# A change to a kernel

A Trainium2 kernel in raw Bass. Each change is traced through the code before it is run; then its result is given, and at the end why.

## The inputs

From the reference program:

~~~python
D_MODEL = 1024
BATCH = 1
SEQ = 2048
DEPTH = 1
GDN_HEAD_DIM = 128
GDN_WIDTH = D_MODEL // 2
GDN_HEADS = GDN_WIDTH // GDN_HEAD_DIM
GDN_CONV = 4
CHUNK = 64
SC_WIDTH = D_MODEL - GDN_WIDTH
SC_GROUPS = 8
SC_CONV = 3
MIX_WIDTH = GDN_WIDTH + SC_WIDTH
IN_COLS = 4 * GDN_WIDTH + 2 * GDN_HEADS + 3 * SC_WIDTH
N_MEM = 256
XATTN_HEADS = 4
XATTN_HEAD_DIM = D_MODEL // XATTN_HEADS
D_FF = ((8 * D_MODEL + 3 * 256 - 1) // (3 * 256)) * 256
EPS = 1e-6
kernel_name = "hybrid_gdn_shortconv_memxattn_block"
_drawn_inputs = setup_inputs
def setup_inputs(seed: int = 0) -> dict:
    key = jax.random.key(seed)
    ks = jax.random.split(key, 24)
    f32 = jnp.float32
    L = DEPTH
    def dense(k, fan_in, shape):
        return jax.random.normal(k, shape, f32) * (fan_in ** -0.5)
    def gain(k, n):
        return 1.0 + 0.02 * jax.random.normal(k, (L, n), f32)
    dt = jnp.exp(jax.random.uniform(ks[5], (L, GDN_HEADS), f32, np.log(1e-3), np.log(1e-1)))
    return {
        "x": jax.random.normal(ks[0], (BATCH, SEQ, D_MODEL), f32),
        "mem": jax.random.normal(ks[1], (BATCH, N_MEM, D_MODEL), f32),
        "norm_mix_g": gain(ks[2], D_MODEL),
        "w_in": dense(ks[3], D_MODEL, (L, D_MODEL, IN_COLS)),
        "conv_qkv_w": dense(ks[4], GDN_CONV, (L, GDN_CONV, 3 * GDN_WIDTH)),
        "a_log": jnp.log(jax.random.uniform(ks[6], (L, GDN_HEADS), f32, 1.0, 16.0)),
        "dt_bias": dt + jnp.log(-jnp.expm1(-dt)),
        "gdn_norm_g": gain(ks[7], GDN_HEAD_DIM),
        "conv_sc_w": dense(ks[8], SC_CONV, (L, SC_CONV, SC_WIDTH)),
        "sc_norm_g": gain(ks[9], SC_WIDTH),
        "w_out": dense(ks[10], MIX_WIDTH, (L, MIX_WIDTH, D_MODEL)),
        "norm_x_g": gain(ks[11], D_MODEL),
        "norm_mem_g": gain(ks[12], D_MODEL),
        "w_xq": dense(ks[13], D_MODEL, (L, D_MODEL, D_MODEL)),
        "w_xk": dense(ks[14], D_MODEL, (L, D_MODEL, D_MODEL)),
        "w_xv": dense(ks[15], D_MODEL, (L, D_MODEL, D_MODEL)),
        "w_xo": dense(ks[16], D_MODEL, (L, D_MODEL, D_MODEL)),
        "norm_ffn_g": gain(ks[17], D_MODEL),
        "w_gate": dense(ks[18], D_MODEL, (L, D_MODEL, D_FF)),
        "w_up": dense(ks[19], D_MODEL, (L, D_MODEL, D_FF)),
        "w_down": dense(ks[20], D_FF, (L, D_FF, D_MODEL)),
        "norm_final_g": 1.0 + 0.02 * jax.random.normal(ks[21], (D_MODEL,), f32),
    }
def setup_inputs(seed=0):
    import zlib
    import numpy as np
    out = dict(_drawn_inputs(seed))
    spreads = {}
    factors = {'gdn_norm_g': 7.845,
     'sc_norm_g': 4.825,
     'norm_x_g': 8.0,
     'norm_mem_g': 8.0,
     'norm_ffn_g': 4.748,
     'norm_final_g': 2.747}
    for name, (base, spread) in spreads.items():
        noise = np.random.default_rng([zlib.crc32(name.encode()), seed]).standard_normal(out[name].shape)
        drawn = base * np.exp(spread * noise) if base else spread * noise
        out[name] = __import__('jax').numpy.asarray(drawn.astype(out[name].dtype))
    for name, factor in factors.items():
        out[name] = (out[name] * factor).astype(out[name].dtype)
    return out
~~~

## The kernel

This version passes the check below. Parts that the changes do not touch are left out, as marked.

~~~python
import concourse.bass as bass
from concourse import mybir
from contextlib import ExitStack
f32 = mybir.dt.float32
f32r = mybir.dt.float32r
ACT = mybir.ActivationFunctionType
ALU = mybir.AluOpType
AX = mybir.AxisListType
P = 128
SEQ = 2048
D = 1024
KT = D // P
HALF = 1024
NHALF = SEQ // HALF
TT = HALF // P
# ... lines 16 to 77 left out
def block_kernel(nc, x, mem, w_units, w_ab, conv_w, sc_w, a_log, dt_bias, gdn_g, sc_g,
                 g_mix, g_mem, g_x, g_ffn, g_fin, out):
    ctx = ExitStack()
    with ctx:
# ... lines 82 to 228 left out
        PS = ctx.enter_context(nc.psum_tensor("PS", [P, 8, 512], f32))
# ... lines 230 to 235 left out
        S = {}
# ... lines 237 to 248 left out
        sems("gct_ready gc_stored ldg ld0 ld1 ldz0 ldz1 sq_ready sqh_ready sql_ready rln_ready rn_ready gu_ready diff_ready egb_ready relu_ready "
             "dec_ready decm_ready am0_ready am_ready kqn_ready qdec_ready kbg_ready "
             "kdec_ready vb_ready a_ready attn_ready x_ready xe_ready t_ready ym_ready wt_ready vnew_ready "
             "s_ready osq_ready ossum_ready ost_ready oln_ready oy_ready ostep on_ready oo_ready "
             "o_stored")
# ... lines 254 to 261 left out
        def bank(b, n=1):
# ... lines 263 to 524 left out
        def load_mix(act, half, kk):
            act.dma_start((mix_first if kk < 2 else mixraw)[:, kk % 2, :],
                          mix_d[(kk + KT // 2) % KT, :, bass.ds(half * HALF, HALF)])\
                .then_inc(S[f"mix_in{kk % 2}"], 16)
# ... lines 529 to 579 left out
        def store_o(act, half, m):
            act.wait_ge(S["oo_ready"], half * TT + m + 1)
            act.dma_start(mix_d[0:NH, :, bass.ds(half * HALF + m * P, P)]
                          .rearrange("h p t -> p h t"), oo[:, :, :]).then_inc(S["o_stored"], 16)
# ... lines 584 to 586 left out
        def sc_rms(act, R, c, b=2):
# ... lines 588 to 804 left out
        def part_hi(act, half, j, s, k, first=False):
# ... lines 806 to 850 left out
        def gates_dve(dve, half, late):
# ... lines 852 to 875 left out
            dve.wait_ge(S["oo_ready"], half * TT)
# ... lines 877 to 893 left out
            step("sp", lambda: dve.scalar_tensor_tensor(flat(g["t3"]), flat(g["t0"]), 0.0,
                                                        flat(g["t3"]), ALU.max, ALU.add))
# ... lines 896 to 963 left out
        def output_o(dve, n, m, par):
            dve.wait_ge(S["ont_full"], n + 1)
            dve.wait_ge(S["o_stored"], n * 16)
            dve.wait_ge(S[f"ldz{par}"], (n - par) * 8 + 16)
            dve.scalar_tensor_tensor(hflat(oo[:, :, :]), bank(7), gdng[:, 0:1],
                                     hflat(zz[:, par, :, :]), ALU.mult, ALU.mult)\
                .then_inc(S["oo_ready"], 1)
# ... lines 971 to 993 left out
        def sc_y_product(dve, R, c):
            dve.wait_ge(S[f"sc_step{c}"], R * 3 + 3)
            dve.wait_ge(S[f"sc_full{c}"], R * 3 + 3)
            dve.wait_ge(S["y_stored"], R * 32)
            dve.tensor_tensor(sc_y[:, c, :], sc_acc[:, c, :], bank(c), ALU.mult)\
                .then_inc(S[f"scy_ready{c}"], 1)
# ... lines 1000 to 1007 left out
            differences(dve, half, 0, 0, True)
            normalise(dve, half * TT, 0)
        def chunk_dve(dve, half, m, par, j, first, last):
            n = half * TT + m
            R = half * 4 + j
            A = dec[par]
            gram = bank(5, 2).rearrange("p b (h s t) -> p b h s t", h=2, s=2)
            two = lambda t: t.rearrange("p (b h) t -> p b h t", b=2)
            for step in STEPS:
                l = int(step[1]) if step[0] in "yx" else 0
                if step == "gram":
                    if not first:
                        output_scale(dve, n - 1)
                    dve.wait_ge(S["gram_full"], n + 1)
                    dve.wait_ge(S["decm_ready"], n * 3 + 3)
                    dve.tensor_tensor(two(am0[:, :, :]), gram[:, :, :, 0, :], two(am0[:, :, :]),
                                      ALU.mult).then_inc(S["am0_ready"], 1)
                    dve.tensor_tensor(two(A[:, 0, :, :]), gram[:, :, :, 0, :], two(A[:, 0, :, :]),
                                      ALU.mult).then_inc(S["a_ready"], 1)
                if step == "a1t":
                    dve.wait_ge(S["vt_full"], n + 1)
                    dve.wait_ge(S["vn_full"], n)
                    dve.tensor_tensor(vb[:, :, :], r4(bank(3)), gate("beta", m), ALU.mult)\
                        .then_inc(S["vb_ready"], 1)
                    dve.wait_ge(S["a1t_full"], n + 1)
                    dve.tensor_tensor(Xm[:, :, :], over_heads(ident[:, :]), r4(bank(2)),
                                      ALU.subtract).then_inc(S["x_ready"], 1)
                    even_columns(dve, n, 1)
                    if not first:
                        outputs_scaled(dve, n - 1)
                    if par == 1:
                        sc_u_product(dve, R, 0)
                    elif not first:
                        sc_y_product(dve, R - 1, 1)
                if step == "y1":
                    dve.tensor_tensor(two(A[:, 1, :, :]), gram[:, :, :, 1, :], two(A[:, 1, :, :]),
                                      ALU.mult).then_inc(S["attn_ready"], 1)
                if step[0] == "x":
                    dve.wait_ge(S["xy_full"], n * 6 + l)
                    dve.wait_ge(S["x_ready"], n * LEVELS + l)
                    dve.tensor_tensor(
                        odd_blocks(Xm[:, :, :], l), odd_blocks(Xm[:, :, :], l),
                        bank(4)[:, 0:NH * P // 2].rearrange("p (m c) -> p m c", c=1 << l),
                        ALU.subtract).then_inc(S["x_ready"], 1)
                    if l < LEVELS - 1:
                        even_columns(dve, n, l + 1)
                if step == "x1":
                    dve.wait_ge(S["kt_full"], n + 1)
                    dve.wait_ge(S["w_full"], n)
                    dve.tensor_tensor(kbg[:, :, :], r4(bank(7)), gate("nbeg", m), ALU.mult)\
                        .then_inc(S["kbg_ready"], 1)
                    if par == 0 and not first:
                        sc_normalise(dve, R - 1, j - 1, 0)
                if step == "x2":
                    dve.wait_ge(S["kv_full"], n)
                    dve.tensor_tensor(kdec[:, :, :], r4(bank(7)), gate("fdec", m), ALU.mult)\
                        .then_inc(S["kdec_ready"], 1)
                    if par == 1:
                        sc_u_product(dve, R, 1)
                if step == "x3" and not first:
                    output_o(dve, n - 1, m - 1, 1 - par)
                if step == "x4":
                    if not last:
                        differences(dve, half, m + 1, 1 - par, False)
                    if par == 0 and not first:
                        sc_normalise(dve, R - 1, j - 1, 1)
                if par == 1 and step in ("x1", "x3", "x4"):
                    sc_tap(dve, R, j, 0, {"x1": 0, "x3": 1, "x4": 2}[step])
                if par == 1 and step == "x5":
                    sc_tap(dve, R, j, 1, 0)
                    sc_tap(dve, R, j, 1, 1)
                if par == 1 and step == "x6":
                    sc_tap(dve, R, j, 1, 2)
                    dve.tensor_copy(sc_halo[:, bass.ds(j, 1), :].rearrange("p n k -> p (n k)"),
                                    sc_u[:, HALF:HALF + 2]).then_inc(S["sc_halo_out"], 1)
                if par == 0 and step == "y6":
                    dve.wait_ge(S["sc_halo_out"], R)
                    dve.tensor_copy(sc_u[:, 0:2], sc_halo[:, bass.ds(j, 1), :]
                                    .rearrange("p n k -> p (n k)")).then_inc(S["sc_halo_in"], 1)
                if step == "x6" and par == 1:
# ... lines 1088 to 1093 stand in the diff
                        .then_inc(S["ossum_ready"], 1)
                    dve.wait_ge(S["ossum_ready"], n + 1)
                    dve.tensor_scalar(ost["t"][:, :], ost["ss"][:, :], 1.0 / HD, EPS, ALU.mult,
                                      ALU.add).then_inc(S["ost_ready"], 1)
                    dve.wait_ge(S["kv_full"], n + 1)
                    dve.wait_ge(S["s_ready"], n * 4)
                    for hh in range(NH):
                        dve.scalar_tensor_tensor(
                            state[:, hh, :], state[:, hh, :],
                            G["elast"][:, bass.ds(m, 1), hh:hh + 1].rearrange("p n h -> p (n h)"),
                            r4(bank(3))[:, hh, :], ALU.mult, ALU.add).then_inc(S["s_ready"], 1)
# ... lines 1105 to 1111 stand in the diff
            sc_normalise(dve, R, 3, 1)
            output_o(dve, n, TT - 1, 1)
        def prep_lo(dve, item):
            src, hi, lo = prep_halves(item)
            if item[0] == "p":
                i = int(item[1:])
                dve.wait_ge(S["pr_full"], PREP[item] + 1)
                dve.wait_ge(S[f"pr_stored{i % 4}"], i // 4 * 16)
                dve.tensor_copy(hi[:, CH:D], src[:, CH:D]).then_inc(S["pr_lo"], 1)
            else:
                dve.wait_ge(S["pr_hi"], PREP[item] + 1)
                dve.tensor_tensor(lo, src, hi.bitcast(f32), ALU.subtract).then_inc(S["pr_lo"], 1)
        def att_max(dve, half, hp, t):
            q = tile_no(half, hp, t)
            par = t % 2
            dve.wait_ge(S["s_full"], q + 1)
            if t >= 2:
                dve.wait_ge(S["p_exp"], q - 1)
            dve.tensor_reduce(smx[:, par, 2, :], bank(par).rearrange("p (e s) -> p e s", e=2),
                              AX.X, ALU.max).then_inc(S["mx_step"], 1)
            dve.wait_ge(S["mx_step"], q + 1)
            dve.tensor_scalar(smx[:, par, 0, :], smx[:, par, 2, :], -XD ** -0.5, None, ALU.mult)\
                .then_inc(S["mx_ready"], 1)
        def att_scale(dve, half, hp, t):
            q = tile_no(half, hp, t)
            par = t % 2
            dve.wait_ge(S["p_exp"], q + 1)
            dve.reciprocal(smx[:, par, 3, :], smx[:, par, 1, :]).then_inc(S["rs_ready"], 1)
            dve.wait_ge(S["rs_ready"], q + 1)
            dve.tensor_tensor(pp[:, par, :, :], pp[:, par, :, :],
                              smx[:, par, 3, :].unsqueeze(2).broadcast_to([P, 2, N_MEM]), ALU.mult)\
                .then_inc(S["p_ready"], 1)
        def att_pt_lo(dve, half, hp, t):
            dve.wait_ge(S["pt_hi"], tile_no(half, hp, t) + 1)
            dve.tensor_tensor(flat(pt_lo[:, t % 3, :, :]), bank(2 + t % 2),
                              flat(pt_hi[:, t % 3, :, :]).bitcast(f32), ALU.subtract)\
                .then_inc(S["pt_lo"], 1)
        def group_lo(dve, half, g):
            hi, lo = group_halves(g)
            dve.wait_ge(S["tr_hi"], group_tr_hi(half, g))
            dve.tensor_tensor(lo, group_out(g), hi.bitcast(f32), ALU.subtract)\
                .then_inc(S[f"tr_lo{g % 2}"], 1)
        def x_sum(dve, half, name):
            kind, p = name.split(".")[0], int(name.split(".")[1])
            def done(other):
                g = GROUPS.index((other, p))
                dve.wait_ge(S[f"tr_full{g % 2}"], group_count(half, g) + 1)
            def made(other):
                dve.wait_ge(S["combined"], combs(half, f"{other}.{p}"))
            left, right = h[:, p, :], h[:, p + 4, :]
            if kind == "t1":
                done("b11")
                dve.wait_ge(S["xn_ready"], norm_no(half, 2, p + 4) + 1)
                dst, a, b = left[:, 0:CH], right[:, 0:CH], left[:, 0:CH]
            elif kind == "t3":
                made("t1")
                dst, a, b = right[:, 0:CH], right[:, CH:D], right[:, 0:CH]
            elif kind == "t2":
                done("b22")
                made("t3")
                dst, a, b = right[:, CH:D], right[:, CH:D], left[:, 0:CH]
            else:
                done("b21")
                made("t2")
                dst, a, b = left[:, CH:D], left[:, CH:D], right[:, CH:D]
            dve.tensor_tensor(dst, a, b, ALU.subtract).then_inc(S["combined"], 1)
        def weight_sums(dve, half, j, s, first=False):
            g, u = gu_raw[s]
            cols = [slice(0, CH), slice(CH, D)]
            dve.wait_ge(S[f"raw_ready{s}"], gu_loads(half, j, s))
            ops = [("s1", u[:, cols[0]], u[:, cols[1]], ALU.add),
                   ("s2", sums["s1"][:, :], g[:, cols[0]], ALU.subtract),
                   ("s4", g[:, cols[1]], sums["s2"][:, :], ALU.subtract),
                   ("s3", g[:, cols[0]], u[:, cols[0]], ALU.subtract)]
            for i, (n, a, b, op) in enumerate(ops):
                k = [p[0] for p in PRODUCTS].index(n)
                if first:
                    if i in (1, 2):
                        dve.wait_ge(S["combined"], combs(half, f"w.{i}"))
                else:
# ... lines 1192 to 1239 left out
        def sc_sums(pe, R, c, b=2):
# ... lines 1241 to 1244 left out
        def chunk_step_pe(pe, half, m, par, j, step, first, last):
# ... lines 1246 to 1253 left out
            if step == "gram":
# ... lines 1255 to 1265 left out
                pe.wait_ge(S["s_ready"], n * 4)
# ... lines 1267 to 1306 left out
            if step == "w":
                pe.wait_ge(S["x_ready"], (n + 1) * LEVELS)
                pe.wait_ge(S["kbg_ready"], n + 1)
                if last:
                    pe.wait_ge(S["oo_ready"], n)
# ... lines 1312 to 1317 left out
            if step == "v":
                pe.wait_ge(S["ym_ready"], (n + 1) * 12)
                pe.wait_ge(S["wt_ready"], n + 1)
                pe.wait_ge(S["s_ready"], n * 4)
# ... lines 1322 to 1345 left out
            if step == "x5" and not last:
                if first:
                    pe.wait_ge(S["kdec_ready"], n + 1)
                else:
                    pe.wait_ge(S["oo_ready"], n)
# ... lines 1351 to 1382 left out
        def att_out(pe, half, hp, t):
            rp = half * ROW_PASSES + R_ATT + hp
            if t == 0:
                pe.wait_ge(S["w_lo_ready"], unit(half, U_ATT) + hp * 8 + 8)
            pe.wait_ge(S["pt_lo"], tile_no(half, hp, t) + 1)
            pe.wait_ge(S[f"row_out{t % 2}"], rp * 4 + t // 2)
            for nh in range(2):
                ns = slice(nh * CH, (nh + 1) * CH)
                out_ap = PS[:, 4 + 2 * (t % 2) + nh, :]
                for kt in range(4):
                    nc.tensor.matmul(out_ap, pt_hi[:, t % 3, kt, :], vw_part(0, kt)[:, ns],
                                     start=kt == 0, stop=False)
                    nc.tensor.matmul(out_ap, pt_hi[:, t % 3, kt, :], vw_part(1, kt)[:, ns],
                                     start=False, stop=False)
                    last = nc.tensor.matmul(out_ap, pt_lo[:, t % 3, kt, :], vw_part(0, kt)[:, ns],
                                            start=False, stop=kt == 3)
            last.then_inc(S[f"row_full{t % 2}"], 1)
        def att_pe(pe, half, hp, first, group):
            for i in range(TT + 3):
                if first <= i < TT:
                    att_scores(pe, half, hp, i)
                if 2 <= i < TT + 2:
                    att_transposes(pe, half, hp, i - 2)
                if i >= 3:
                    att_out(pe, half, hp, i - 3)
                if group is not None and TT - 1 <= i < TT + 2:
                    for g in (range(0, 2), range(2, 6), range(6, 9))[i - TT + 1]:
                        group(g)
        block = ctx.enter_context(nc.Block())
        @block.sync
        def _(sp):
            def load_unit(n, source, slot):
                if not isinstance(n, int) or n >= 2:
                    sp.wait_ge(S["w_lo_ready"], n - 1)
                sp.dma_start(raw[slot][:, :], w_units[bass.ds(source, 1), :, :]
                             .rearrange("n p c -> p (n c)")).then_inc(S[f"raw_ready{slot}"], 16)
            def load_att(half, i):
                n = unit(half, U_ATT + i)
                sp.wait_ge(S["w_lo_ready"], n - 1)
                sp.dma_start(raw[i % 2][:, :], att_d[att_unit(i), :, :])\
                    .then_inc(S[f"raw_ready{i % 2}"], 16)
            def load_gain(g, before):
                sp.wait_ge(S["xn_ready"], before)
                sp.dma_start(gain[:, :], g[0:1, :].broadcast_to([P, D])).then_inc(S["gain_in"], 16)
            for dst, src in ((mem_in[:, :, :], mem.rearrange("(t p) c -> p t c", p=P)), (cw[:, :, :, :], conv_w), (scw[:, :, :], sc_w), (scg[:, :, :], sc_g),
                             (gdng[:, :], gdn_g),
                             (nega[:, :], a_log[0:1, :].broadcast_to([P, NH])),
                             (dtb[:, :], dt_bias[0:1, :].broadcast_to([P, NH]))):
                sp.dma_start(dst, src).then_inc(S["const_in"], 16)
            sp.dma_start(gain[:, :], g_mem[0:1, :].broadcast_to([P, D])).then_inc(S["gain_in"], 16)
            sp.wait_ge(S["const_made"], 9)
            sp.dma_start(raw[2][:, 0:KT * 8], w_ab).then_inc(S["const_in"], 16)
            def load_x(half, k):
                    sp.wait_ge(S["xn_ready"], half * (norm_no(0, 3, 2 * k + 1) + 1))
                    sp.dma_start(h[:, 2 * k:2 * k + 2, :], x[half * TT + 2 * k:half * TT + 2 * k + 2, :, :]
                                 .rearrange("n p c -> p n c")).then_inc(S[f"h_in{k}"], 16)
                    if k == 1:
                        sp.wait_ge(S["row_full1"], half * ROW_PASSES * 4)
                        sp.dma_start(gain_mix[:, :], g_mix[0:1, :].broadcast_to([P, D]))\
                            .then_inc(S["gain_in"], 16)
            for n in range(4 * KT):
                source = n if n < 2 * KT else SRC_ATT + (n % KT) // 2 * 4 + n % 2 + (2 if n >= 3 * KT else 0)
                if KT <= n < KT + 4:
                    load_x(0, n - KT)
                if 4 <= n < 2 * KT + 4:
                    sp.wait_ge(S["w_lo_ready"], n - 3)
                elif 2 * KT + 4 <= n < 3 * KT + 4:
                    sp.wait_ge(S["pr_full"], PREP[f"t{n - 4 - 2 * KT}"] + 1)
                elif n >= 4:
                    sp.wait_ge(S["w_lo_ready"], n - 3 - KT)
                sp.dma_start(prep_raw[n % 4][:, :], w_units[source, :, :])\
                    .then_inc(S[PREP_RAW[n % 4]], 16)
            for half in range(NHALF):
                if half > 0:
                    for k in range(TT // 2):
                        load_x(half, k)
                with sp.Fori(0, NH) as j:
                    for u in range(4):
                        load_unit(unit(half, U_QKVZ + j * 4 + u), SRC_QKVZ + j * 4 + u, u % 2)
                load_gain(g_x, norm_no(half, 1, 0))
# ... lines 1463 to 1480 stand in the diff
                    if i == 10:
                        load_gain(g_ffn, norm_no(half, 2, 0))
                    load_att(half, i)
                def load_units(dst, sem, first):
                    for i in range(2):
                        sp.dma_start(dst[i][:, :], w_units[bass.ds(first + i, 1), :, :]
                                     .rearrange("n p c -> p (n c)")).then_inc(sem, 16)
                def load_gu(j, s):
                    load_units(gu_raw[s], S[f"raw_ready{s}"], SRC_FFN + j * 6 + 2 * s)
                def load_down(j, s):
                    load_units(gu_raw[s], S[f"raw_ready{s}"], SRC_FFN + (j * 2 + s) * 6 + 4)
                def store_a(j, s):
                    made, row = of_f(half, j, s, 2, 2), bass.ds(j * 2 + s, 1)
                    sp.wait_ge(S["a_made"], made)
                    for i, c in enumerate((0, 2)):
                        sp.dma_start(a_d[row, :, i * CH:(i + 1) * CH]
                                     .rearrange("n p c -> p (n c)"), copied[s][c][:, :])\
                            .then_inc(S[f"a_stored{s}"], 16)
                def load_mid(j, s):
                    stored = 32 * (half * NPAIR + j * 2 + s + 1)
                    rows = [bass.ds((j * 2 + s) * 2 + i, 1) for i in range(2)]
                    for i in range(2):
                        sp.wait_ge(S[f"a_stored{i}"], stored)
                        sp.dma_start(mid_raw[s][i][:, :],
                                     a_d[rows[i], :, :].rearrange("n p c -> p (n c)"))\
                            .then_inc(S[f"raw_ready{s}"], 16)
                def load_h(k):
                    sp.dma_start(h[:, 2 * k:2 * k + 2, :],
                                 h_d[2 * k:2 * k + 2, :, :].rearrange("n p c -> p n c"))\
                        .then_inc(S[f"h_in{k}"], 16)
                sp.wait_ge(S["w_lo_ready"], unit(half, U_ATT + ATT_UNITS))
                for par in range(2):
                    sp.wait_ge(S[f"tr_full{par}"], transposed(half, 2))
                load_gu(0, 1)
                for t in range(TT):
                    if t == 4:
                        sp.wait_ge(S["ss_ready"], norm_no(half, 2, 3) + 1)
                        load_gu(0, 0)
                    sp.wait_ge(S[f"row_out{t % 2}"],
                               (half * ROW_PASSES + R_ATT + 1) * 4 + t // 2 + 1)
                    if t % 2 == 1:
                        sp.wait_ge(S[f"h_in{t // 2}"], h_loads(half, 3))
                    sp.dma_start(h_d[t, :, :], h[:, t, :]).then_inc(S[f"h_in{t // 2}"], 16)
                with sp.Fori(0, NPAIR - 1) as j:
                    for s in range(2):
                        split = part_no(half, j, s, SPLITS - 1) + 1
                        unit_no = SRC_FFN + (j + 1) * 6 + 2 * s
                        sp.wait_ge(S["w_lo_ready"], split)
                        load_units(gu_raw[s], S[f"raw_ready{s}"], unit_no)
                        store_a(j, s)
                last = NPAIR - 1
                sp.wait_ge(S["w_lo_ready"], part_no(half, last, 0, 5) + 1)
                sp.wait_ge(S["combined"], sums_made(half, last, 0, 4))
                load_down(0, 0)
                load_h(1)
                sp.wait_ge(S["w_lo_ready"], part_no(half, last, 1, SPLITS - 1) + 1)
                sp.wait_ge(S["raw_ready0"], down_loads(half, 0, 0) - 32)
                load_mid(0, 0)
                store_a(last, 0)
                sp.wait_ge(S["combined"], sums_made(half, last, 1, 4))
                load_down(0, 1)
                sp.wait_ge(S["prod_full"], prods(half, last, 1, 1))
                load_mid(0, 1)
                sp.wait_ge(S["a_stored0"], 32 * (half + 1) * NPAIR)
                load_h(2)
                sp.wait_ge(S["prod_full"], prods(half, last, 1, SPLITS - 1))
                load_h(0)
                store_a(last, 1)
                sp.wait_ge(S["a_stored1"], 32 * (half + 1) * NPAIR)
                load_h(3)
                with sp.Fori(0, NPAIR // 2 - 1) as j:
                    for s in range(2):
                        split, unit_no = down_no(half, j, s, 3) + 1, SRC_FFN + (j * 2 + 2 + s) * 6 + 4
                        sp.wait_ge(S["w_lo_ready"], split)
                        load_units(gu_raw[s], S[f"raw_ready{s}"], unit_no)
                        load_mid(j + 1, s)
                sp.wait_ge(S["w_lo_ready"], down_no(half, NPAIR // 2 - 1, 0, 3) + 1)
                load_down(NPAIR // 2, 0)
                load_mid(NPAIR // 2, 0)
                load_gain(g_fin, norm_no(half, 3, 0))
# ... lines 1561 to 1684 left out
        def _(act):
# ... lines 1686 to 1772 left out
            for half in range(NHALF):
                act.preload_act_table_set("natural_log_exp_and_others")
                norm_act(half, 0, lambda t: act.wait_ge(S[f"h_in{t // 2}"], h_loads(half, 1)))
# ... lines 1776 to 1817 left out
                for i in range(KT // 2):
# ... lines 1819 to 1824 left out
                    if i == 0:
                        act.wait_ge(S["oo_ready"], (half + 1) * TT)
                        act.wait_ge(S["y_stored"], (half + 1) * 16 * 8)
                        act.wait_ge(S["o_stored"], (half + 1) * 16 * TT)
# ... lines 1829 to 1870 left out
        def _(dve):
# ... lines 1872 to 1910 left out
            for half in range(NHALF):
# ... lines 1912 to 1934 left out
                def first_add(t):
                    if t % 2 == 0:
                        dve.wait_ge(S[f"h_in{t // 2}"], h_loads(half, 2))
# ... lines 1938 to 1956 left out
                def x_norm_tile(t):
                    dve.wait_ge(S[f"h_in{t // 2}"], h_loads(half, 3 + t % 2))
# ... lines 1959 to 2008 left out
                with dve.Fori(0, NPAIR - 1) as j:
                    for t in range(TT):
                        dve.wait_ge(S[f"h_in{t // 2}"], h_loads(half, 5))
# ... lines 2012 to 2015 left out
        def _(pe):
# ... lines 2017 to 2213 left out
            for half in range(NHALF):
# ... lines 2215 to 2224 left out
                        pe.wait_ge(S[f"tr_lo{par}"], transposed(half, 0) + 2 + 2 * c)
                    for k in range(KT):
                        ks = slice(k * 8, k * 8 + P)
                        cs = slice(c * CH, (c + 1) * CH)
                        last = three(PS[:, c, :], wab_hi[:, ks], wab_lo[:, ks],
                                     act_hi[:, k, cs], act_lo[:, k, cs], k == 0, k == KT - 1)
                    last.then_inc(S[f"ab_full{c}"], 1)
                pe.wait_ge(S["ab_out"], (half + 1) * 2)
                for t in range(TT):
                    last = nc.tensor.transpose(PS[:, 6 + t // 4, t % 4 * P:(t % 4 + 1) * P],
                                               ab_t[:, t * P:(t + 1) * P], ident[:, :])
                last.then_inc(S["abt_full"], 1)
                with pe.Fori(0, NH) as j:
                    R = half * NH + j
                    for u in range(4):
                        n = unit(half, U_QKVZ + j * 4 + u)
                        pe.wait_ge(S["w_lo_ready"], n + 1)
                        for c in range(NCH):
                            g = u * 2 + c
                            b = g % 4
                            if g >= 4:
                                pe.wait_ge(S[f"qkvz_out{b}"], CONV_OUT[g - 4] + R * CONV_OUT_PER[b])
                            else:
                                pe.wait_ge(S["stage_ready"], R * 8)
                                pe.wait_ge(S[f"qkvz_out{b}"], R * CONV_OUT_PER[b])
                            for k in range(KT):
                                last = col_slice(PS[:, b, :], u, c, k)
                            last.then_inc(S[f"qkvz_full{b}"], 1)
                pe.wait_ge(S["stage_ready"], (half + 1) * NH * 8)
                for b in range(4):
                    pe.wait_ge(S[f"qkvz_out{b}"], (half + 1) * NH * CONV_OUT_PER[b])
                pe.wait_ge(S["gate_step_dve"], half * GATE_DVE + GD["g"])
                nc.tensor.matmul(PS[:, 7, 0:TT * NH], upto[:, :], flat(G["g"][:, :, :]),
                                 start=True, stop=True)
                nc.tensor.matmul(PS[:, 7, TT * NH:2 * TT * NH], ones[:, :], flat(G["g"][:, :, :]),
                                 start=True, stop=True).then_inc(S["gate_gc_full"], 1)
                def chunk_pe(m, par, j, first, last):
                    R = half * 4 + j
                    n_u = unit(half, U_MIX + j * 3)
                    done = par * CHUNK_SLICES
                    for step, fill in zip(STEPS, FILL_FIRST if first else FILL_LAST if last else FILL):
                        chunk_step_pe(pe, half, m, par, j, step, first, last)
                        for s in range(done, done + fill):
                            u, c, k = s // (NCH * KT), s // KT % NCH, s % KT
                            if k == 0:
                                if c == 0:
                                    pe.wait_ge(S["w_lo_ready"], n_u + u + 1)
                                if u == 0:
                                    pe.wait_ge(S[f"scy_ready{c}"], R)
                                elif u == 1:
                                    pe.wait_ge(S["c_out"], R * 2 + c + 1)
                                else:
                                    pe.wait_ge(S["u_ready"], R * 2 + c + 1)
                            product = col_slice(PS[:, c, :], u, c, k)
                            if k == KT - 1:
                                product.then_inc(S[f"sc_full{c}"], 1)
                        done += fill
                pe.wait_ge(S["gate_step_dve"], half * GATE_DVE + GD["gl"])
                nc.tensor.transpose(PS[0:TT * NH, 7, 64:64 + P], flat(G["gc"][:, :, :]), ident[:, :])\
                    .then_inc(S["gate_gc_full"], 1)
                chunk_pe(0, 0, 0, True, False)
                with pe.Fori(0, 3) as j:
                    chunk_pe(j * 2 + 1, 1, j, False, False)
                    chunk_pe(j * 2 + 2, 0, j + 1, False, False)
                chunk_pe(TT - 1, 1, 3, False, True)
                n = half * TT + TT - 1
                def outputs_left():
                    pe.wait_ge(S["attn_ready"], n + 1)
                    sc_sums(pe, half * 4 + 3, 1, 6)
                    pe.wait_ge(S["wt_ready"], n + 1)
                    transpose_o(pe, n)
                for i in range(KT // 2):
                    hi = [mix_rows(i)[0][:, k, :] for k in (0, 1)]
                    lo = [mix_rows(i)[1][:, k, :] for k in (0, 1)]
                    final = i == KT // 2 - 1
                    n_u = unit(half, U_OUT + 2 * i)
                    def ready(t, i=i):
                        if t == 0:
                            pe.wait_ge(S["mix_lo_ready"], half * KT + 2 * i + 2)
                        if t == 0 and i == 0:
# ... lines 2305 to 2310 stand in the diff
                        pe.wait_ge(S["oo_ready"], (half + 1) * TT)
                        pe.wait_ge(S["s_ready"], (half + 1) * TT * 4)
                        pe.wait_ge(S["scyn_ready"], (half + 1) * 8)
                    row_pass(half, half * ROW_PASSES + i, n_u, [2 * i % 4, 2 * i % 4 + 1], hi, lo,
                             ready, 1 if final else None,
                             (lambda: att_scores(pe, half, 0, 0)) if final else None,
                             outputs_left if i == 0 else None)
                transpose_last(half, 1)
                att_pe(pe, half, 0, 1, None)
                att_pe(pe, half, 1, 0, lambda g: transpose_group(half, g))
                first_gate_up(half)
                gate_up_pe(half, 0, 1)
                with pe.Fori(0, NPAIR - 1) as j:
                    for s in range(2):
                        gate_up_pe(half, j + 1, s)
                pe.wait_ge(S["joined"], half * NF * JOINS + (NF - 1) * JOINS + 3)
                with pe.Fori(0, NPAIR // 2) as j:
                    for s in range(2):
                        down_pass(half, j, s)
                down_pass(half, NPAIR // 2, 0)
_VECTORS = {"g_mix": "norm_mix_g", "g_mem": "norm_mem_g", "g_x": "norm_x_g",
            "g_ffn": "norm_ffn_g", "g_fin": "norm_final_g"}
def _units(inputs):
    import numpy as np
    def columns(w, first, count):
        w = w[:, first:first + count * P].reshape(KT, P, count, P)
        return w.transpose(2, 1, 0, 3).reshape(count, P, D)
    def rows(w):
        return w.reshape(-1, P, D)
    w = {k: np.asarray(inputs[k])[0] for k in
         ("w_in", "w_out", "w_xq", "w_xk", "w_xv", "w_xo", "w_gate", "w_up", "w_down")}
    width = NH * HD
    q, k, v, z = (columns(w["w_in"], i * width, NH) for i in range(4))
    first = 4 * width + 2 * NH
    b, c, hh = (columns(w["w_in"], first + i * width, 4) for i in range(3))
    wo = rows(w["w_out"])
    xq, xo = columns(w["w_xq"], 0, KT), rows(w["w_xo"])
    gate, up, down = columns(w["w_gate"], 0, FF // P), columns(w["w_up"], 0, FF // P), rows(w["w_down"])
    parts = [columns(w["w_xk"], 0, KT), rows(w["w_xv"])]
    parts += [np.stack([q, k, v, z], 1).reshape(-1, P, D)]
    parts += [np.stack([c, hh, b], 1).reshape(-1, P, D)]
    parts += [np.concatenate([wo[4:], wo[:4]])]
    parts += [np.concatenate([xq.reshape(XH, 2, P, D), xo.reshape(XH, 2, P, D)], 1)
              .reshape(-1, P, D)]
    parts += [np.concatenate([np.stack([gate, up], 1).reshape(NPAIR, 4, P, D),
                              down.reshape(NPAIR, 2, P, D)], 1).reshape(-1, P, D)]
    units = np.concatenate(parts)
    ab = w["w_in"][:, 4 * width:first].reshape(KT, P, 2 * NH).transpose(1, 0, 2).reshape(P, -1)
    return units, ab
def kernel(**inputs):
    import numpy as np
    import concourse.bacc as bacc
    from concourse.bass_utils import run_bass_kernel_spmd
    a = {k: np.asarray(v) for k, v in inputs.items()}
    units, ab = _units(a)
    arrays = {
        "x": a["x"].reshape(SEQ // P, P, D),
        "mem": a["mem"].reshape(N_MEM, D),
        "w_units": units,
        "w_ab": ab,
        "conv_w": a["conv_qkv_w"][0].reshape(4, 3, NH, P).transpose(3, 2, 1, 0),
        "sc_w": a["conv_sc_w"][0].reshape(3, 4, P).transpose(2, 1, 0),
        "a_log": a["a_log"].reshape(1, NH),
        "dt_bias": a["dt_bias"].reshape(1, NH),
        "gdn_g": a["gdn_norm_g"].reshape(P, 1),
        "sc_g": a["sc_norm_g"].reshape(4, P, 1).transpose(1, 0, 2),
    }
    for name, source in _VECTORS.items():
        arrays[name] = a[source].reshape(1, D)
    arrays = {k: np.ascontiguousarray(v) for k, v in arrays.items()}
    nc = bacc.Bacc("TRN2", target_bir_lowering=False, num_devices=1)
    aps = {k: nc.dram_tensor("in_" + k, v.shape, mybir.dt.from_np(v.dtype),
                             kind="ExternalInput").ap() for k, v in arrays.items()}
    out = nc.dram_tensor("out", (SEQ // P, P, D), f32, kind="ExternalOutput").ap()
    block_kernel(nc, out=out, **aps)
    r = run_bass_kernel_spmd(nc, [{"in_" + k: v for k, v in arrays.items()}], core_ids=[0])
    return r.results[0]["out"].reshape(1, SEQ, D)
~~~

## The check

Each version is built for the chip and then run in the instruction-level simulator with its race detector on. The run must end, and the outputs must be finite and agree with the reference within bounds. A version can fail by a data race, a semaphore race, a deadlock, NaN or inf, wrong values, a read of memory that it has not written, or a refusal by the build. The simulator fills memory that was never written with NaN and refuses most reads of bytes that still belong to an earlier tile.

## Change 1, to the kernel above

~~~diff
--- before.py
+++ after.py
@@ -1088,6 +1088,8 @@
                     sc_y_product(dve, R, 0)
                 if step == "w" and not last:
                     normalise(dve, n + 1, 1 - par)
+                if step == "w" and last:
+                    sc_y_product(dve, R, 1)
                 if step == "o":
                     dve.wait_ge(S["osq_ready"], n + 1)
                     dve.tensor_reduce(ost["ss"][:, :], osq[:, :, :], AX.X, ALU.add)\
@@ -1105,7 +1107,6 @@
         def end_dve(dve, half, add):
             R = half * 4 + 3
             n = half * TT + TT - 1
-            sc_y_product(dve, R, 1)
             normalise_o(dve, n)
             sc_normalise(dve, R, 3, 0)
             add(0)
@@ -1463,18 +1464,21 @@
                 with sp.Fori(0, 4) as j:
                     for u in range(3):
                         load_unit(unit(half, U_MIX + j * 3 + u), SRC_MIX + j * 3 + u, u)
+                def load_residual(k):
+                    sp.dma_start(h[:, 2 * k:2 * k + 2, :],
+                                 x[half * TT + 2 * k:half * TT + 2 * k + 2, :, :]
+                                 .rearrange("n p c -> p n c")).then_inc(S[f"h_in{k}"], 16)
                 for kk in range(KT):
                     load_unit(unit(half, U_OUT + kk), SRC_OUT + kk, kk % 2)
                     if kk == 1:
                         sp.wait_ge(S["vnew_ready"], (half + 1) * TT)
                         sp.wait_ge(S["kv_full"], (half + 1) * TT)
-                        for k in range(TT // 2):
-                            if k == 3:
-                                sp.wait_ge(S["oo_ready"], (half + 1) * TT)
-                                sp.wait_ge(S["o_stored"], (half + 1) * 16 * TT)
-                            sp.dma_start(h[:, 2 * k:2 * k + 2, :],
-                                         x[half * TT + 2 * k:half * TT + 2 * k + 2, :, :]
-                                         .rearrange("n p c -> p n c")).then_inc(S[f"h_in{k}"], 16)
+                        for k in range(3):
+                            load_residual(k)
+                    if kk == 3:
+                        sp.wait_ge(S["oo_ready"], (half + 1) * TT)
+                        sp.wait_ge(S["o_stored"], (half + 1) * 16 * TT)
+                        load_residual(3)
                 for k in range(4):
                     sp.wait_ge(S[f"pr_stored{k}"], 4 * 16)
                 for i in range(ATT_UNITS):
@@ -2305,6 +2309,7 @@
                             for c in range(NCH):
                                 pe.wait_ge(S[f"scy_ready{c}"], (half + 1) * 4)
                         if t == 1 and i == 0:
+                            pe.wait_ge(S["s_ready"], (half + 1) * TT * 4)
                             pe.wait_ge(S["scln_ready"], half * 8 + 7)
                             pe.wait_ge(S["vnew_ready"], n + 1)
                     if final:
~~~

### Trace

1. The hunks, in order.
 - `chunk_dve`, step "w", last chunk: adds `sc_y_product(dve, R, 1)`. It touches `sc_y[:, 1]`, `sc_acc[:, 1]`, PSUM bank 1, `sc_step1`, `sc_full1`, `y_stored`, `scy_ready1`.
 - `end_dve`: drops the same call, which stood after the last chunk.
 - SP: residual loads 0 to 2 stay after unit kk=1. Load 3, with its waits on `oo_ready` and `o_stored`, moves behind unit kk=3. It touches `h[:, 6:8]`, `h_in3`, `raw[0]`, `raw[1]`.
 - PE `ready`, t=1, i=0: adds a wait for `s_ready >= (half+1)*TT*4`.

2. Count of the moved product. With half 0, m=7, j=3, R=3, it waits for `sc_step1 >= 12`, `sc_full1 >= 12`, `y_stored >= 96`. The c=1 taps come at x5 (two) and x6 (one), `R*3+3` = 12 in all. The "x6" step is a solve step and the call at "w" is issued later, provided "w" follows x6 in `STEPS`; the `STEPS` line is left out, but PE's "w" waits for `x_ready >= (n+1)*LEVELS`, so the solve precedes it. For half 1, R=7 gives 24, 24 and 224. Both calls are on DVE, and exactly one increment of `scy_ready1` remains per R: three at "a1t" through `R - 1` and one at the last "w". Totals are 4 and 8, as PE's `(half + 1) * 4` needs.

3. Can the earlier wait on `sc_full1` close a cycle? The twelfth increment follows slice s=47 (u=2, c=1, k=7). Which step has that slice is left out with `FILL_LAST`. Take the worst place, behind PE's final step. DVE then stands at "w" without having run "o". Step "o" produces `ossum_ready`, `ost_ready` and the last four `s_ready`. Printed PE waits inside the chunk include `s_ready >= n*4`, `x_ready`, `kbg_ready`, `oo_ready >= n`, `ym_ready`, `wt_ready`, and for the fill `u_ready >= R*2+2`. For n=7, `s_ready >= 28` was met by chunk 6. `oo_ready >= 7` comes from `output_o` at x3. `u_ready` comes from the x2 product. `kbg` and `kdec` are made at x1 and x2. Nothing printed in PE's chunk asks for DVE's "o" of the same chunk. `chunk_dve` contains no increment of `ym_ready`, `wt_ready` or `vnew_ready`, so those come from elsewhere. The ACT code is left out; it would close a cycle if it waited on `ost_ready` before making something PE needs for its fill, and no printed line shows that.

4. Is the moved product safe on its operands? Bank 1 holds the third product once `sc_full1` reaches 12. The next PE writer of bank 1 must wait for `scy_ready1`: within chunks through `scy_ready{c} >= R` at u=0, and in the row pass at t=0, i=0 through `(half+1)*4`. Both still exist. `sc_y[:, 1]` was last stored for R=2, and `y_stored >= 96` covers all six of those stores (6*16 = 96). The stores for R=3 come behind `sc_normalise(dve, R, 3, 0)` in `end_dve`, still later on DVE, so no early store can fill that count. The operands are those of the old call, one from PSUM and one from SBUF. This closes.

5. What did the old place of `scy_ready1` guard in silence? DVE incremented it after the four state updates, which read `r4(bank(3))`. The product waited for its own inputs, and the DVE queue is in order. PE's wait at t=0, i=0 therefore also held row tiles back until bank 3 had been read. The new place, before "o", drops that cover. Could PE then overwrite kv in bank 3? The Trainium skill's PSUM page states that engines colliding on one bank and quadrant are not arbitrated, so a wait is needed. The added `pe.wait_ge(S["s_ready"], (half + 1) * TT * 4)` gives 32 for half 0 and 64 for half 1, exactly 4 updates times 8 chunks, and is attached to each update itself.

6. Is t=1 early enough? `row_pass` is left out, so its banks are inferred from its guards. At t=0 the waits are on `scy_ready0` and `scy_ready1`, the readers of banks 0 and 1. At t=1 they are `scln_ready`, whose sums default to `b=2`, and `vnew_ready`, the reader of the vn product; `vb` on bank 3 waits for `vn_full`, so vn lies in bank 3. So t=0 takes banks 0 and 1, and t=1 takes 2 and 3. Had t=0 taken bank 3, the existing late `vnew_ready` wait would have no purpose there. Bank 3 is therefore guarded at the tile that first writes it.

7. Banks 4 to 7 in pass 0. `outputs_left` puts short-convolution sums in bank 6 and transposes o into a bank read as `bank(7)`. Sums into bank 6 wait for `attn_ready >= n+1`, the last DVE read of gram in banks 5 and 6. `kbg` and `kdec` read bank 7 at x1 and x2, before the moved product. The DVE state update reads only bank 3. `normalise_o` already came after the old product, so `scy_ready1` never protected what it reads. The final pass keeps its own waits on `oo_ready`, `s_ready` and `scyn_ready`.

8. Does the new PE wait deadlock? `s_ready` 32 needs DVE "o": `osq_ready >= 8` and `kv_full >= 8`. `kv_full` is PE's and is demanded by the state update in the chunk as before; previously t=0 already depended on the whole of "o" through `scy_ready1`. The PE demand is now only later, never stronger. It closes.

9. ACT may square `sc_y[:, 1]` earlier. If its scratch shared bytes with `osq`, the old order would have protected DVE's reduction. The ACT routine that squares it is left out. The same routine serves R-1, c=1 in middle chunks under a product made at "a1t", when other chunk work is live, which speaks against shared bytes but does not prove it.

10. SP trips, half 0. kk=0 and kk=1 load; `vnew_ready >= 8` and `kv_full >= 8`; h loads 0, 1, 2. kk=2 waits for `w_lo_ready >= U+1`, with U the first output unit number, so `raw[0]` has been split. kk=3 waits for U+2, so `raw[1]` has been split. Then come `oo_ready >= 8`, `o_stored >= 128` and h load 3. The two waits travel with the load, so `h[:, 6:8]` is written no sooner. Load 3 now also needs units U and U+1 split, which pass 0 on PE needs anyway. DVE needs `h_in3` only at t=6, by `first_add`. SP's wait on `oo_ready` needs pass 0's `outputs_left`, not units U+2 and U+3.

11. Units U+2 and U+3 now arrive before the last output. They overwrite `raw[0]` and `raw[1]` behind `w_lo_ready`. The splitter's slot waits are left out; pass weights use slots `[2*i%4, 2*i%4+1]`, so pass 1 uses slots 2 and 3 while pass 0 uses 0 and 1. `h_in3` still gets one increment of 16 here, after the earlier one that the normalisation consumed, so no count is shared by two open loads.

12. Weighing. The riskiest change is the lost protection of kv in bank 3, closed by the new `s_ready` wait at t=1. The moved residual keeps both waits and gains only dependencies that pass 0 already has. What stays open is in unseen ACT lines and `FILL_LAST`: scratch shared with `osq`, or a cycle through the "w" wait. Nothing printed leads to either. The forecast is a pass.

Verdict before the run: it passes the check (chance of passing: 79 in 100).

### Result

The version passed the check. It also gave the right result on a Trainium2 chip.

## Why change 1 passed

A near version failed with a data race:

~~~text
PsumBankConflict: PSUM bank conflict (core 0): PE WRITE(PS) and the earlier DVE READ(PS) both use PSUM bank 3, partitions 0-31, and nothing orders them: the earlier instruction is DVE instruction #527 and engine PE is only synchronized with DVE instructions through #523.
[cut]
~~~

From that version to this one:

~~~diff
--- before.py
+++ after.py
@@ -2310,4 +2310,5 @@
                                 pe.wait_ge(S[f"scy_ready{c}"], (half + 1) * 4)
                         if t == 1 and i == 0:
+                            pe.wait_ge(S["s_ready"], (half + 1) * TT * 4)
                             pe.wait_ge(S["scln_ready"], half * 8 + 7)
                             pe.wait_ge(S["vnew_ready"], n + 1)
~~~

The place most easily broken is PSUM bank 3. DVE's four state updates at step "o" read `r4(bank(3))`. Before the change, `sc_y_product(dve, R, 1)` followed them in `end_dve`, so PE's wait for `scy_ready1 >= (half+1)*4` at `t == 0 and i == 0` also covered those reads. The product now stands at "w". Its own reads of bank 1 are still covered, but the state updates are not.

The near version lacks only `pe.wait_ge(S["s_ready"], (half + 1) * TT * 4)`. Its message gives a PE write and an earlier DVE read of bank 3, with PE synchronized only through #523 and the reader at #527. The message does not name the pair. The reader is likely one of the four state updates and the writer one of the second row tile's matmuls, since the added wait on `s_ready` removes the fault; which update is #527 cannot be told from the printed lines. The added wait asks for 32, then 64, which are all updates through that half.

The rule is in the message and in the Trainium skill's PSUM page: two engines must be ordered by bank and quadrant. The moved `h[:, 6:8]` load keeps its waits on `oo_ready` and `o_stored`.

The trace in hindsight. The forecast was right. Steps 5 and 6 decided it: the lost cover of `scy_ready1`, and the `s_ready` wait placed before the tile that writes bank 3. The counts recompute: 12 and 96 for R=3, 24 and 224 for R=7, `s_ready` 32 and 64.

Step 6 rested on left-out `row_pass`. Its "so vn lies in bank 3" is a guess, because the `vn_full` wait before `vb` may only protect the buffer `vb`. The near message confirms a PE write to bank 3, not that placement of vn. Steps 3, 9 and 11 rested on left-out `FILL_LAST`, ACT and splitter lines. The passing run settles their doubts about a cycle, the `osq` scratch and the raw slots for the simulator; the chip run gave the right result.

To carry over. When a signalling instruction moves earlier on its in-order queue, list the reads it used to follow, and check that each later PSUM writer which waited on that signal is still ordered after those reads, at or before the tile that first writes their bank.
